# A change to a kernel

A Trainium2 kernel in Tile. Each change is traced through the code before it is run; then its result is given, and at the end why.

## The inputs

From the reference program:

~~~python
D_MODEL = 1024
BATCH = 1
SEQ = 1024
DEPTH = 1
DEC_BATCH = 8
DEC_SEQ = 4
PAST_LEN = 8192
PAGE_SIZE = 128
A_WIDTH = D_MODEL // 2
A_GROUPS = 4
A_GROUP_DIM = A_WIDTH // A_GROUPS
CHUNK = 128
B_HEADS = 8
HEAD_DIM = 64
B_WIDTH = B_HEADS * HEAD_DIM
KV_HEADS = 2
GQA = B_HEADS // KV_HEADS
BLOCK = 64
N_SELECT = 16
WINDOW = 512
CMP_HIDDEN = HEAD_DIM
N_KV_SLOTS = 6
N_PAGED_SLOTS = 4
QBLOCK = 128
D_FF = ((8 * D_MODEL // 3) + 127) // 128 * 128
CONV_W = 3
EPS = 1e-6
NEG = -1e30
FORCE_SCORE = 1e4
PAD_POS = -(2 ** 30)
KV_COLS = N_KV_SLOTS * KV_HEADS * HEAD_DIM
IN_COLS = 2 * A_WIDTH + B_WIDTH + KV_COLS + 3 * B_HEADS + 2 * D_MODEL
SPLIT_IDX = (2 * A_WIDTH, 2 * A_WIDTH + B_WIDTH, 2 * A_WIDTH + B_WIDTH + KV_COLS,
             2 * A_WIDTH + B_WIDTH + KV_COLS + 3 * B_HEADS)
kernel_name = "hybrid_gmlp_nsa_convffn_adaln_step"
~~~

The reference program's inputs, by name, type and shape:

~~~text
x_prompt: float32 [1, 1024, 1024]
x_sample: float32 [8, 4, 1024]
cache_kv: float32 [1, 640, 128, 4, 2, 64]
state_kv_win: float32 [1, 8, 512, 2, 2, 64]
state_ffn_conv: float32 [1, 8, 2, 5632]
page_table: int32 [8, 64]
c_prompt: float32 [1, 1024]
c_sample: float32 [8, 1024]
w_ada: float32 [1, 1024, 6144]
b_ada: float32 [1, 6144]
g_norm1: float32 [1, 1024]
w_in: float32 [1, 1024, 4376]
ln_v_g: float32 [1, 512]
ln_v_b: float32 [1, 512]
w_spatial: float32 [1, 4, 128, 128]
b_spatial: float32 [1, 4, 128]
cmp_pe: float32 [1, 2, 64, 64]
cmp_w1: float32 [1, 2, 64, 64, 64]
cmp_b1: float32 [1, 2, 64]
cmp_w2: float32 [1, 2, 64, 64]
cmp_b2: float32 [1, 2, 64]
w_branch_a: float32 [1, 512, 1024]
w_branch_b: float32 [1, 512, 1024]
w_out: float32 [1, 1024, 1024]
g_norm2: float32 [1, 1024]
w_up: float32 [1, 1024, 5632]
w_conv: float32 [1, 3, 5632]
b_conv: float32 [1, 5632]
w_down: float32 [1, 2816, 1024]
g_final: float32 [1024]
~~~

## The kernel

This version passes the check below. Parts that the changes do not touch are left out, as marked.

~~~python
from contextlib import ExitStack
import concourse.bass as bass
import concourse.tile as tile
from concourse import mybir
F32 = mybir.dt.float32
F32R = mybir.dt.float32r
BF = mybir.dt.bfloat16
I32 = mybir.dt.int32
AF = mybir.ActivationFunctionType
OP = mybir.AluOpType
AX = mybir.AxisListType
PSUM = bass.MemoryType.PSUM
R = 1056
NP = 1024
CH = ((0, 384), (384, 768), (768, 1056))
HR, HB = 528, 264
EPS = 1e-6
NEG = -1e30
AHEAD = 2
US = 2265
S2, S3 = 4, 2
EARLY = 8
TILES = (4, 5, 1, 6, 0, 7, 2, 3)
YP = (0, 1, 3, 5, 7), (2, 5)
VD = (0, 2, 4, 6, 8)
SCALE = {1: "dppd", 2: "ppddppdd"}
THIRD = (0, 1)
PAIRS = (0, 4, 1, 5, 2, 6, 3, 7) + tuple(range(8, 22))
class TP:
    count = 0
    def __init__(self, pool):
        self.pool = pool
    def __call__(self, shape, dt=F32, tag=None, bufs=None):
        TP.count += 1
        kw = {"name": f"t{TP.count}"}
        if tag is not None:
            kw["tag"] = tag
            kw["bufs"] = bufs
        return self.pool.tile(shape, dt, **kw)
    def release(self):
        self.pool.release()
def step_kernel(tc, A):
    nc = tc.nc
    sync, act, dve, pool, pe = nc.sync, nc.scalar, nc.vector, nc.gpsimd, nc.tensor
    spent = [0]
    def mm(out, lhsT, rhs, start, stop, skip=False):
        m, n = lhsT.shape[-1], rhs.shape[-1] if len(rhs.shape) == 2 else rhs.shape[-1] * rhs.shape[-2]
        spent[0] += n * m * 4 / 128 if lhsT.dtype == F32 else n
        return pe.matmul(out, lhsT, rhs, start=start, stop=stop, skip_group_check=skip)
    def turned_by(out, x):
        spent[0] += 240
        return pe.transpose(out, x, ident)
    def behind(ins):
        queue = ExitStack()
        for i in ins:
            queue.enter_context(tc.issue_after(i.ins))
        return queue
    def new_pool(name, side=None):
        kw = {} if side is None else {"side": side}
        return TP(tc.alloc_tile_pool(name=name, bufs=1, reuse_waits="tile", **kw))
    dram = TP(tc.alloc_tile_pool(name="dram", bufs=1, space=bass.MemoryType.DRAM))
    def psum_pool(n):
        return TP(tc.alloc_tile_pool(name=f"psum{n}", bufs=1, reuse_waits="tile", space=PSUM))
    psum = psum_pool(0)
    def pA():
        return psum([128, 512], F32, "A", 4)
    def pT():
        return psum([128, 512], F32, "T", 2)
    def pU():
        return psum([128, 512], F32, "U", 2)
    def pD():
        return psum([128, 2, 512], F32, "D", 2)
    def pM():
        return psum([128, 512], F32, "M", 4)
    C = new_pool("consts")
    C2 = new_pool("consts2", "right")
    S = new_pool("slots")
    NS = 24
    def slot(dt=F32):
        return S([128, R], dt, "S", NS)
# ... lines 81 to 111 left out
    def tmpi(shape, dt=F32):
        p, n = shape
        if room[0] % R + n > R:
            room[0] += -room[0] % R
        at = room[0]
        room[0] += n
        t = scratch[at // R][0:p, at % R:at % R + n]
        return t if dt == F32 else t.bitcast(dt)
    pi = tmpi([128, 1], I32)
    pool.iota(pi, pattern=[[0, 1]], base=0, channel_multiplier=1)
    ci = tmpi([128, 128], I32)
    pool.iota(ci, pattern=[[1, 128]], base=0, channel_multiplier=0)
    def part(shift, mask):
        a = tmpi([128, 1], I32)
        dve.tensor_scalar(a, pi, shift, mask, op0=OP.logical_shift_right, op1=OP.bitwise_and)
        f = tmpi([128, 1])
        dve.tensor_copy(f, a)
        return f
    def col(shift, mask, n=128):
        a = tmpi([128, n], I32)
        dve.tensor_scalar(a, ci[:, 0:n], shift, mask, op0=OP.logical_shift_right, op1=OP.bitwise_and)
        f = tmpi([128, n])
        dve.tensor_copy(f, a)
        return f
    p_t, p_b4, p_g, p_h = part(2, 3), part(5, 3), part(0, 3), part(4, 1)
    p_raw, p_q = part(0, 127), part(2, 31)
    c_q, c_j = col(2, 31), col(0, 3)
    grp = C2([128, 128])
    dve.tensor_scalar(grp, c_q, p_q, None, op0=OP.is_equal)
# ... lines 141 to 156 left out
    dve.tensor_scalar(old_win, old_win, -1.0, -NEG, op0=OP.add, op1=OP.mult)
    c_b4, c_t = col(5, 3), col(2, 3)
    c_bt = tmpi([128, 128])
    dve.tensor_scalar(c_bt, c_b4, 4.0, None, op0=OP.mult)
# ... lines 161 to 166 left out
    head01 = C2([128, 8])
    c_raw = col(0, 127)
    dve.tensor_scalar(head01, c_raw[:, 0:8], p_head, None, op0=OP.is_equal)
    tri32 = C2([128, 32])
# ... lines 171 to 174 left out
    W = new_pool("weights", "right")
    wq, RAWS = sync, 4
    R1 = new_pool("r1", "right")
    R0 = new_pool("r0")
    hblk = R1([32, 2, 64])
    pool.memset(hblk, 1.0)
    pool.affine_select(out=hblk, in_=hblk, pattern=[[-16, 2], [0, 64]], compare_op=OP.is_ge,
                       fill=0.0, base=0, channel_multiplier=1)
    pool.affine_select(out=hblk, in_=hblk, pattern=[[16, 2], [0, 64]], compare_op=OP.is_ge,
                       fill=0.0, base=15, channel_multiplier=-1)
    cT = R0([128, 8, 9])
    sync.dma_start(cT, A["cT"])
    X = R0([128, 8, R])
    xs = [X[:, k] for k in range(8)]
    def x_load(c):
        a, b = CH[c]
        for k in (0, 4):
            sync.dma_start(X[:, k:k + 4, a:b], A["xT"][k:k + 4, :, a:b].rearrange("k p r -> p k r"))
    x_load(0)
    bada = C2([128, 48])
# ... lines 195 to 198 left out
    dve.memset(sc, 0.0)
    th = R0([128, 8, 9])
    act.activation(th, cT, AF.Tanh, scale=0.5)
    dve.tensor_scalar(th, th, 0.5, 0.5, op0=OP.mult, op1=OP.add)
    dve.tensor_tensor(sc[:, :, 0:9], th, cT, op=OP.mult)
    mod = C([128, 48, 9])
    WP = 524
    def ada_load(ch, raw, per, queue):
        tiles = []
        for p0 in range(0, 8, per):
            t = raw()
            queue.dma_start(t, A["w_ada"][ch][:, p0 * 512:(p0 + per) * 512])
            tiles.append(t)
        return tiles
    def ada_chunk(ch, tiles, per, own, bank, bank2):
        ps = bank()
# ... lines 215 to 221 left out
        pt = bank2()
        v = pt[:, 0:64].rearrange("p (f c) -> p f c", c=16)
        for f in range(4):
            mm(v[:, f, 0:9], modev[:, f * 128:(f + 1) * 128], rep[:, 0:9], True, True)
        dve.tensor_tensor(mod[:, ch * 4:ch * 4 + 4], v[:, :, 0:9],
                          bada[:, ch * 4:ch * 4 + 4, None].to_broadcast([128, 4, 9]), op=OP.add)
    def mod_scale(which, norm, f=0, n=8):
        m = C([128, n, 9])
        dve.tensor_scalar(m, mod[:, which * 8 + f:which * 8 + f + n], 1.0, None, op0=OP.add)
        dve.tensor_tensor(m, m, g123[:, norm, f:f + n, None].to_broadcast([128, n, 9]), op=OP.mult)
        return m
    def row_sums(pv, ts):
        w = ts[0].shape[1]
        for i in range(-(-w // 128)):
            n = min(128, w - 128 * i)
            for k, t in enumerate(ts):
                m = mm(pv[0:n, i:i + 1], t[:, 128 * i:128 * i + n], ones, k == 0, k == len(ts) - 1)
        return m
    def rstd_rows(acc, a, b, pv=None):
# ... lines 241 to 255 left out
        for i in range(nt):
            n = min(128, w - 128 * i)
            m2 = pe.transpose(pr[:, 128 * i:128 * i + n], y[0:n, i:i + 1].to_broadcast([n, 128]), ident[0:n, 0:n])
        return pr[:, 0:w], m1, m2
    roots = []
    def newton_rsqrt(v, n):
        y = C([128, n], F32, f"rs_y{n}", 3)
        t = C([128, n], F32, f"rs_t{n}", 3)
        act.activation(t, v, AF.Sqrt)
        dve.reciprocal(y, t)
        dve.tensor_tensor(t, y, v, op=OP.mult)
        dve.scalar_tensor_tensor(t, t, -0.5, y, op0=OP.mult, op1=OP.mult)
        roots.append(dve.scalar_tensor_tensor(y, t, 1.5, y, op0=OP.add, op1=OP.mult))
        return y
    def modulate(t, f, scale, shift, a, b, eng=dve):
        e = min(b, NP) - a
        act.activation(t[:, 0:e], t[:, 0:e], AF.Identity, scale=scale[:, f, 0:1], bias=shift[:, f, 0:1])
        if b > NP:
            ts = t[:, e:b - a].rearrange("p (b t) -> p b t", t=4)
            eng.tensor_tensor(ts, ts, scale[:, f, 1:9, None].to_broadcast([128, 8, 4]), op=OP.mult)
            eng.tensor_tensor(ts, ts, shift[:, f, 1:9, None].to_broadcast([128, 8, 4]), op=OP.add)
    def split(t, hi, lo):
        act.copy(hi, t)
        dve.tensor_tensor(lo, t, hi.bitcast(F32), op=OP.subtract)
    RB = R0([128, R])
    def x_stats(c):
        a, b = CH[c]
        sq = [R0([128, 384], F32, "sq", 8)[:, 0:b - a] for k in range(8)]
        for k in range(8):
            act.activation(sq[k], xs[k][:, a:b], AF.Square)
            if k:
                dve.tensor_tensor(sq[0], sq[0], sq[k], op=OP.add)
        pv = pT()
        row_sums(pv, sq[0:1])
        act.copy(RB[:, a:b], rstd_rows(None, a, b, pv)[0])
    def x_mult(c):
        a, b = CH[c]
        for k in range(8):
            (pool if k % 3 == 2 else dve).tensor_tensor(xs[k][:, a:b], xs[k][:, a:b], RB[:, a:b], op=OP.mult)
    def wload(src, n):
        raw = W([128, WP], F32, "raw", RAWS)[:, 0:n]
        wq.dma_start(raw, src)
        hi = W([128, WP], F32R, "hi", 4)[:, 0:n]
        lo = W([128, WP], F32R, "lo", 4)[:, 0:n]
        split(raw, hi, lo)
        return hi, lo
    def rows_weights(ch):
        return [wload(A["w_rows"][ch][:, p0 * 262:(p0 + 2) * 262], 524) for p0 in range(0, 8, 2)]
    half = lambda: slot()[:, 0:1024]
    def ada_early(chunks):
        for ch in chunks:
            for _ in ada_chunk(ch, early[ch], 2, lambda: slot()[:, 0:512], pU, pT):
                pass
    early = {ch: ada_load(ch, half, 2, sync) for ch in (2, 3)}
    wr = rows_weights(2)
    for c in (1, 2):
        x_load(c)
    early |= {ch: ada_load(ch, half, 2, sync) for ch in (0, 1)}
    x_stats(0)
    x_mult(0)
    ada_early((2, 3))
    for c in (1, 2):
        x_stats(c)
        x_mult(c)
    ptab = C2([8, 64], I32)
    act.dma_start(ptab, A["pt"])
    dve.tensor_scalar(ptab, ptab, 0, 639, op0=OP.max, op1=OP.min)
    w1s = [slot() for _ in range(4)]
    for i in range(4):
        sync.dma_start(w1s[i][:, 0:1024], A["w1"][:, i * 8:(i + 1) * 8].rearrange("p d c -> p (d c)"))
    pec = R1([128, 32, 2])
    act.dma_start(pec, A["pe"])
    w2 = C2([128, 2, 64])
    dve.memset(w2, 0.0)
    for s in range(2):
        act.dma_start(w2[64 * s:64 * s + 64, s], A["w2"][64 * s:64 * s + 64])
    b1 = C2([128, 1])
    act.dma_start(b1, A["b1"])
    b2k = C2([128, 1])
    for h in range(2):
        act.dma_start(b2k[64 * h:64 * h + 64], A["b2"][0:64])
    b2v = C2([128, 2, 64])
    act.dma_start(b2v, bass.AP(tensor=A["b2"].tensor, offset=A["b2"].offset + 64, ap=[[0, 128], [0, 2], [1, 64]]))
    wq = act
    A1 = [mod_scale(1, 0, f, 4) for f in (0, 4)]
    B1 = mod[:, 0:8]
    hh = [slot(F32R) for _ in range(8)]
    hl = [slot(F32R) for _ in range(8)]
    def scaled_tile(k, a, b):
        t, hi = xs[k][:, a:b], hh[k][:, a:b]
        col = A1[k // 4][:, k % 4, 0:1]
        act.activation(hi, t, AF.Copy, scale=col)
        dve.scalar_tensor_tensor(hl[k][:, a:b], t, col, hi.bitcast(F32), op0=OP.mult, op1=OP.subtract)
    def h_tile(k, a, b):
        t = xs[k][:, a:b]
        e = min(b, NP) - a
        if k % 3 == 1:
            act.activation(t[:, 0:e], t[:, 0:e], AF.Identity, scale=A1[k // 4][:, k % 4, 0:1], bias=B1[:, k, 0:1])
        else:
            dve.tensor_scalar(t[:, 0:e], t[:, 0:e], A1[k // 4][:, k % 4, 0:1], B1[:, k, 0:1], op0=OP.mult, op1=OP.add)
        if b > NP:
            ts = t[:, e:b - a].rearrange("p (b t) -> p b t", t=4)
            dve.tensor_tensor(ts, ts, A1[k // 4][:, k % 4, 1:9, None].to_broadcast([128, 8, 4]), op=OP.mult)
            dve.tensor_tensor(ts, ts, B1[:, k, 1:9, None].to_broadcast([128, 8, 4]), op=OP.add)
        hi = act.copy(hh[k][:, a:b], t)
        return hi, (pool if k % 3 == 2 else dve).tensor_tensor(hl[k][:, a:b], t, hh[k][:, a:b].bitcast(F32),
                                                                 op=OP.subtract)
    def weights_t(src, K):
        hi, lo = [], []
        for p0 in range(0, K, 4):
            n = min(4, K - p0)
            a, b = wload(src[:, p0 * 128:(p0 + n) * 128], n * 128)
            for i in range(n):
                hi.append(a[:, i * 128:(i + 1) * 128])
                lo.append(b[:, i * 128:(i + 1) * 128])
        return hi, lo
    def products(w, xh, xl, a, b, evac, behind=(), bank=pA):
        ps = bank()[:, 0:b - a]
        K = len(xh)
        for k in reversed(range(K)):
            with ExitStack() as queue:
                for step, ins in behind:
                    if K - 1 - k >= step:
                        queue.enter_context(tc.issue_after(ins.ins))
                mm(ps, w[0][k], xh[k][:, a:b], k == K - 1, False)
                mm(ps, w[0][k], xl[k][:, a:b], False, False)
                mm(ps, w[1][k], xh[k][:, a:b], False, k == 0)
        evac(a, b, ps)
    def dense(src, K, xh, xl, evac, load_weights=weights_t):
        w = load_weights(src, K)
        for a, b in CH:
            products(w, xh, xl, a, b, evac)
    def after(t):
        dve.tensor_copy(t[0:1, 0:1], G[0:1, 6, 12:13])
        return t
    G = C2([128, 9, 24])
    vs_new = C2([128, 256])
    dve.memset(vs_new, 0.0)
    def rows(ch, steps=[(tt, k) for tt in range(9) for k in range(8)]):
        hi, lo = [], []
        for a, b in wr:
            for i in range(2):
                hi.append(a[:, i * 262:(i + 1) * 262])
                lo.append(b[:, i * 262:(i + 1) * 262])
        banks = {}
        for tt, k in steps:
            n = 128 if tt < 8 else 32
            c0 = tt * 128
            x0 = min(c0, R - 128)
            if k == 0:
                banks[tt] = pA()[:, 0:262]
            ps = banks[tt]
            mm(ps, hh[k][:, x0:x0 + 128], hi[k], k == 0, False)
            mm(ps, hh[k][:, x0:x0 + 128], lo[k], False, False)
            mm(ps, hl[k][:, x0:x0 + 128], hi[k], False, k == 7)
            if k < 7:
                continue
            ps = ps[c0 - x0:128]
            if ch != 2 or tt == 8:
                dve.tensor_copy(G[0:n, tt, 6 * ch:6 * ch + 6], ps[:, 256:262])
            if ch < 2:
                if ch == 0 and tt in VD:
                    dve.tensor_copy(vn[tt][:, ch * 256:(ch + 1) * 256], ps[:, 0:256])
                else:
                    act.copy(vn[tt][:, ch * 256:(ch + 1) * 256], ps[:, 0:256])
                if ch == 1:
                    act.activation(vn[tt], vn[tt], AF.Gelu_apprx_tanh)
                continue
            if ch == 2 and tt < 8:
                unshifted.append(R0([128, 384], F32, "sq", 8)[:, 0:262])
                act.copy(unshifted[-1], ps)
                continue
            rk = R1([128, 256], F32, "rk", 3)[0:n]
            act.copy(rk, ps[:, 0:256])
            pool.dma_start(A["o_rows"][ch - 2][c0:c0 + n], rk)
            if ch == 3 and tt == 8:
                dve.tensor_copy(vs_new[0:32], rk)
    unshifted = []
    def shift_rows():
        bh, bl = R1([128, 8], F32R), R1([128, 8], F32R)
        split(B1[:, :, 0], bh, bl)
        ps = pA()[:, 0:262]
        for k in range(8):
            a, b = wr[k // 2]
            c = 262 * (k % 2)
            hi, lo = (t[:, k:k + 1].to_broadcast([128, 128]) for t in (bh, bl))
            mm(ps, hi, a[:, c:c + 262], k == 0, False)
            mm(ps, hi, b[:, c:c + 262], False, False)
            mm(ps, lo, a[:, c:c + 262], False, k == 7)
        for tt, rk in enumerate(unshifted):
            dve.tensor_tensor(rk, rk, ps, op=OP.add)
            dve.tensor_copy(G[:, tt, 12:18], rk[:, 256:262])
            pool.dma_start(A["o_rows"][0][128 * tt:128 * tt + 128], rk[:, 0:256])
            v = rk[:, 0:256].rearrange("p (s h e d) -> p s h e d", s=2, h=2, e=2)
            for be in range(2):
                for dh in range(2):
                    (dve if dh else pool).tensor_copy(
                        xb[64 * dh:64 * dh + 64, :, :, 2 * tt + be, :].rearrange("p d s h -> p s h d"),
                        v[64 * be:64 * be + 64, :, :, dh, :])
    LATE = 9
    KC, VC = slot(), slot()
    kc_of = lambda b: KC[:, b * 128:(b + 1) * 128]
    vc_of = lambda b: VC[:, b * 128:(b + 1) * 128]
    def w1(d, s):
        return w1s[d // 8][:, (d % 8) * 128 + 64 * s:(d % 8) * 128 + 64 * s + 64]
    b1t = C2([128, 1])
    pages, starts, freed = ([], [], []), [], {}
    def load_pages(items, after=None, share=(1, 4, 6), depth=2):
        for n in range(0, len(items), 4):
            i = items[n][2]
            own = 2 if share == "pool" and n == 12 else int(len(starts) % 8 in share) if share != "pool" else 0
            queue, kind = ((sync, mybir.EngineType.SP), (act, mybir.EngineType.Activation),
                           (pool, mybir.EngineType.Pool))[own]
            before = pages[own]
            def load():
                return nc.values_load_multi_w_load_instructions(
                    ptab[i // 64:i // 64 + 1, i % 64:i % 64 + 4], engines=[kind],
                    min_val=0, max_val=639, skip_runtime_bounds_check_because="the table was clamped on chip")[1]
            with ExitStack() as order:
                if len(before) >= depth:
                    order.enter_context(tc.issue_after(before[-depth].ins))
# ... lines 477 to 479 left out
            for (dst, src, _), r in zip(items[n:n + 4], rs):
                d = queue.dma_start(dst, src[bass.ds(r, 1)].rearrange("g p c -> p (g c)"))
            before.append(d)
            starts.append(d)
    hidden = []
    paged = {}
    def compress_load(n):
        b, half = n // 2, n % 2
        home = "b" if n >= LATE and n % 2 else "a"
        st = (R2B if home == "b" else PG)([128, 32, 256], F32, "st", 1)
        load_pages([(st[:, i], A["pcmp"], b * 64 + half * 32 + i) for i in range(32)], freed.get(home),
                   () if n == 5 else (1, 4, 6))
        paged[n] = st, home
    def compress(n):
        if n not in paged:
            compress_load(n)
        st, home = paged.pop(n)
        ps = pU()
        for d in range(32):
            for s in range(2):
                m = mm(ps[64 * s:64 * s + 64, 0:128], w1(d, s),
                       st[:, :, s * 128 + 4 * d:s * 128 + 4 * d + 4], d == 0, d == 31)
            if d == 0 and hidden:
                compress_end(m)
        return n, ps, home
    def compress_act(n, ps, home):
        g = small(128, "pa", 3).rearrange("p (h c) -> p h c", h=2) if n == 15 else PG([128, 2, 64], F32, "g", 1)
        freed[home] = act.activation(g.rearrange("p h n -> p n h"), ps[:, 0:128].rearrange("p (n h) -> p n h", h=2),
                                     AF.Gelu_apprx_tanh, bias=b1t)
        hidden.append((n, g))
    def compress_end(m=None, bank=None):
        n, g = hidden.pop()
        b, half = n // 2, n % 2
        q0 = 64 * half
        pt = (bank or (pT if n >= 14 else pU))()
        with behind([m] if m else []):
            for h in range(2):
                mm(pt[64 * h:64 * h + 64, 0:64], w2[:, 0], g[:, h], True, True)
            for h in range(2):
                mm(pt[q0:q0 + 64, 64 + 64 * h:128 + 64 * h], g[:, h], w2[:, 1], True, True)
        with tc.high_priority() if n >= 14 else ExitStack():
            dve.tensor_scalar(kc_of(b)[:, 64 * half:64 * half + 64], pt[:, 0:64], b2k, None, op0=OP.add)
            dve.tensor_tensor(vc_of(b)[q0:q0 + 64], pt[q0:q0 + 64, 64:192],
                              b2v[q0:q0 + 64].rearrange("p h d -> p (h d)"), op=OP.add)
    last = []
    xc = R1([128, 32, 2, 33])
    xb = xc[:, :, :, 0:32].rearrange("p d s (n h) -> p d s n h", h=2)
    pool.tensor_copy(xc[:, :, :, 32], pec)
    for c in range(3):
        for k in range(8):
            scaled_tile(k, CH[c][0], min(CH[c][1], NP))
        rows(2, [(tt, k) for h in (range(4), range(4, 8)) for tt in range(3 * c, min(3 * c + 3, 8)) for k in h])
    ada_early((0, 1))
    for c in (2, 0, 1):
        with behind(last):
            for k in range(8):
                last = h_tile(k, *CH[c])
        if c == 2:
            shift_rows()
            rows(2, [(8, k) for k in range(8)])
    R0.release()
    PG = new_pool("pages")
    with behind(last):
        wr = rows_weights(3)
    rows(3)
    wr = rows_weights(0)
    first = compress(0)
    kcb = C2([128, 2, 16])
    dve.memset(kcb, 0.0)
    vcb = C2([128, 4, 128])
    dve.memset(vcb, 0.0)
    ps = pU()
    for d in range(32):
        for s in range(2):
            mm(ps[64 * s:64 * s + 64, 0:33], w1(d, s), xc[:, d, s], d == 0, d == 31)
    dve.tensor_tensor(b1t, ps[:, 32:33], b1, op=OP.add)
    gp = R1([128, 32])
    act.activation(gp.rearrange("p (h n) -> p n h", h=2), ps[:, 0:32].rearrange("p (n h) -> p n h", h=2),
                   AF.Gelu_apprx_tanh, bias=b1t)
    pt = pT()
    for h in range(2):
        mm(pt[64 * h:64 * h + 64, 0:16], w2[0:64, 0], gp[0:64, 16 * h:16 * h + 16], True, True)
    for h in range(2):
        dve.tensor_scalar(kcb[64 * h:64 * h + 64, h], pt[64 * h:64 * h + 64, 0:16],
                          b2k[64 * h:64 * h + 64], None, op0=OP.add)
    pt = pT()
    mm(pt[0:32, 0:64], gp[64:128], w2[64:128, 1], True, True)
    vt = R1([32, 64])
    dve.tensor_tensor(vt, pt[0:32, 0:64], b2v[0:32, 0], op=OP.add)
    for j in range(4):
        dve.tensor_tensor(vcb[32 * j:32 * j + 32, j].rearrange("p (h d) -> p h d", h=2),
                          vt[:, None, :].to_broadcast([32, 2, 64]), hblk, op=OP.mult)
    compress_act(*first)
    R1.release()
    RV = new_pool("rv", "right")
    RV2 = new_pool("rv2", "right")
    vn = [RV([128, 512]) for _ in range(8)] + [RV([32, 512])]
    lng = after(RV2([128, 512], F32, "sg", 2))
    lnb = after(RV2([128, 512], F32, "sg", 2))
    sync.dma_start(lng, bass.AP(tensor=A["ln"].tensor, offset=A["ln"].offset, ap=[[0, 128], [1, 512]]))
    sync.dma_start(lnb, bass.AP(tensor=A["ln"].tensor, offset=A["ln"].offset + 512, ap=[[0, 128], [1, 512]]))
    wspf = after(RV2([128, 512]))
    wsp = wspf.rearrange("p (g t) -> p g t", g=4)
    sync.dma_start(wsp, A["wspT"])
    pool.affine_select(out=wsp, in_=wsp, pattern=[[0, 4], [1, 128]], compare_op=OP.is_ge,
                       fill=0.0, base=0, channel_multiplier=-1)
    bspf = after(RV2([128, 512]))
    bsp = bspf.rearrange("p (g t) -> p g t", g=4)
    sync.dma_start(bsp, bass.AP(tensor=A["b_sp"].tensor, offset=A["b_sp"].offset,
                                ap=[[0, 128], [128, 4], [1, 128]]))
    wsp4 = RV2([32, 4, 4])
    for b in range(8):
        sync.dma_start(wsp4[4 * b:4 * b + 4], A["wspT"][0:4, :, 0:4])
    wsps = RV2([32, 4, 8, 4])
    for g in range(4):
        dve.tensor_tensor(wsps[:, g], wsp4[:, g, None, :].to_broadcast([32, 8, 4]),
                          tri32[0:32].rearrange("p (b t) -> p b t", t=4), op=OP.mult)
    rows(0)
    wr = rows_weights(1)
    compress_act(*compress(1))
    rows(1)
    compress_act(*compress(2))
    mv = RV2([128, 9, 2])
    dve.memset(mv, 1.0)
    for tt in range(9):
        n = 128 if tt < 8 else 32
        st = RV2([128, 6], F32, "bn", 2)[0:n]
        dve.bn_stats(st, vn[tt])
        dve.bn_aggr(mv[0:n, tt], st)
    vv = C2([128, 9])
    dve.tensor_scalar(vv, mv[:, :, 1], EPS, None, op0=OP.add)
    y = newton_rsqrt(vv, 9)
    for tt in range(9):
        n = 128 if tt < 8 else 32
        dve.tensor_scalar(vn[tt], vn[tt], mv[0:n, tt, 0:1], y[0:n, tt:tt + 1],
                          op0=OP.subtract, op1=OP.mult)
        dve.tensor_tensor(vn[tt], vn[tt], lng[0:n], op=OP.mult)
        dve.tensor_tensor(vn[tt], vn[tt], lnb[0:n], op=OP.add)
    sync.dma_start(A["o_vch"], vn[8])
    act.activation(G[:, 0:8], G[:, 0:8], AF.Tanh, scale=0.5)
    act.activation(G[0:32, 8], G[0:32, 8], AF.Tanh, scale=0.5)
    dve.tensor_scalar(G[:, 0:8], G[:, 0:8], 0.5, 0.5, op0=OP.mult, op1=OP.add)
    dve.tensor_scalar(G[0:32, 8], G[0:32, 8], 0.5, 0.5, op0=OP.mult, op1=OP.add)
    sig_d = dram([16, 128, R])
    stored = []
    def merge_gate(j, sg):
        dense(A["w_t"][10 + j], 8, hh, hl,
              lambda a, b, ps, sg=sg: act.activation(sg[:, a:b], ps, AF.Tanh, scale=0.5))
        dve.tensor_scalar(sg, sg, 0.5, 0.5, op0=OP.mult, op1=OP.add)
        stored.append(pool.dma_start(sig_d[j], sg))
        return sg
    ya_d = dram([4, 128, R])
    for j in range(4):
        u = slot()
        dense(A["w_t"][j], 8, hh, hl,
              lambda a, b, ps, u=u: act.activation(u[:, a:b], ps, AF.Gelu_apprx_tanh))
        for s in range(3):
# ... lines 637 to 651 left out
            pool.tensor_tensor(uc, uc, tmp[:, 0:w], op=OP.mult)
        sync.dma_start(ya_d[j], u)
        if j % 2:
            compress_act(*compress(3 + j // 2))
# ... lines 656 to 658 left out
    QB = C2([128, 8, 2, 4, 4])
    dve.memset(QB, 0.0)
    k_new = C2([128, 2, 32])
    def query(j):
        q = slot()
        dense(A["w_t"][4 + j], 8, hh, hl,
              lambda a, b, ps, t=q: act.mul(t[:, a:b], ps, 0.125))
        for h in range(2):
            dve.tensor_copy(QB[64 * h:64 * h + 64, :, h, :, j],
                            q[64 * h:64 * h + 64, NP:R].rearrange("p (b t) -> p b t", t=4))
        pool.dma_start(q_d[j], q)
    kr_of = []
    def key(j):
        kr = slot()
        kr_of.append(kr)
        dense(A["w_t"][8 + j], 8, hh, hl, lambda a, b, ps, t=kr: act.copy(t[:, a:b], ps))
        dve.tensor_copy(k_new[:, j], kr[:, NP:R])
        pool.dma_start(A["o_k"][j], kr)
        if j == 1:
            for b in range(8):
                pool.dma_start(A["o_wsk"][b][:, 508:512], kr[:, NP + 4 * b:NP + 4 * b + 4])
    GR = C2([128, 2, 3])
    GS = C2([128, 8])
    MB = C2([128, 8, 32])
    YCW = C2([128, 2, 128])
    def small(w, tag, bufs):
        return C2([128, w], F32, tag, bufs)
    def blocks(gr, bank):
        pt = bank()
# ... lines 688 to 694 left out
        ps = bank()
# ... lines 696 to 698 left out
        nm = small(1, "ps", 3)
        dve.tensor_reduce(nm, ps[:, 0:128], axis=AX.X, op=OP.max, negate=True)
        p = small(128, "pa", 3)
        su = small(1, "ps", 3)
        act.activation(p, ps[:, 0:128], AF.Exp, bias=nm, accum_out=su)
        r = small(1, "ps", 3)
        dve.tensor_scalar(r, su, 1e-30, None, op0=OP.max)
        dve.reciprocal(r, r)
        dve.tensor_scalar(p, p, r, None, op0=OP.mult)
        yield US * 6
        pt = bank()
        mm(pt[:, 0:4], rep, g4, True, True)
        dve.tensor_copy(GS[:, 4 * gr:4 * gr + 4], pt[:, 0:4])
        pt = bank()
        mm(pt[:, 0:128], grp, p, True, True)
        MA = small(128, "pa", 3)
# ... lines 715 to 717 left out
        m8 = small(8, "m8", 2)
        dve.max(m8, wk)
        dve.match_replace(wk, m8, wk, -1.0)
        m8 = small(8, "m8", 2)
        dve.max(m8, wk)
        dve.memset(m8[:, 5:8], -5.0)
        dve.match_replace(wk, m8, wk, -1.0)
        dve.tensor_scalar(wk, wk, 0.0, NEG, op0=OP.is_ge, op1=OP.mult)
        pt = bank()
        pe.transpose(pt[:, 0:128], p, ident)
        pct = small(128, "pa", 3)
        act.copy(pct, pt[:, 0:128])
        yield US * 8
        pt = bank()
# ... lines 732 to 742 left out
        pt = bank()
# ... lines 744 to 765 left out
    KX = new_pool("kx", "right")
    R3 = new_pool("r3", "right")
    KH, KL = [], []
    def key_tiles(j):
        k0, k1 = slot(F32R), slot(F32R)
        l0, l1 = slot(F32R), KX([128, NP], F32R) if j else slot(F32R)
        f = kr_of[j][:, 0:NP]
        for h, k, l in ((0, k0, l0), (1, k1, l1)):
            own, other = slice(64 * h, 64 * h + 64), slice(64 - 64 * h, 128 - 64 * h)
            act.copy(k[own, 0:NP], f[own])
            act.copy(k[other, 0:NP], f[own])
            dve.tensor_tensor(l[own, 0:NP], f[own], k[own, 0:NP].bitcast(F32), op=OP.subtract)
            dve.tensor_copy(l[other, 0:NP], l[own, 0:NP].bitcast(F32))
        KH.append((k0, k1))
        KL.append((l0, l1))
    def queries(i, l):
        c0 = 128 * i
        qs = slot(F32R)
        dve.tensor_copy(qs[0:1, 0:1], l[0:1, 0:1].bitcast(F32))
        for j in range(4):
            q = qt[j][:, c0:c0 + 128]
            for h in range(2):
                own, other = slice(64 * h, 64 * h + 64), slice(64 - 64 * h, 128 - 64 * h)
                c = (4 * h + j) * 128
                act.copy(qs[own, c:c + 128], q[own])
                dve.tensor_tensor(qs[other, c:c + 128], q[own], qs[own, c:c + 128].bitcast(F32), op=OP.subtract)
        return qs
    key_tiles(0)
# ... lines 794 to 797 left out
    VV = [slot(), slot()]
# ... lines 799 to 810 left out
    def page_buffer():
        n = len(uses)
        uses.append(None)
        assert n < 4 or uses[n - 4] is not None
        return n, R3S([128, 4, 4, 256], F32, f"st{n % 4}", 1), uses[n - 4] if n >= 4 else None
    YS = R3([128, 8, 32])
    near = {}
    def near_scores(gr):
        use, st, _ = page_buffer()
# ... lines 820 to 825 left out
        ps = pM()
# ... lines 827 to 829 left out
        pt = pM()
# ... lines 831 to 843 left out
    def near_turn(gr):
        use, wv, s = near[gr]
        pst = R3([128, 640], F32, "pst", 2)
        pt = pM()
        for k in range(4):
            turned_by(pt[:, 128 * k:128 * k + 128], s[:, 128 * k:128 * k + 128])
        act.copy(pst[:, 0:512], pt)
        pt = pM()
        turned_by(pt[0:32, 0:128], s[:, 512:544])
        pool.memset(pst[:, 512:640], 0.0)
        dve.tensor_copy(pst[0:32, 512:640], pt[0:32, 0:128])
        near[gr] = use, wv, pst
# ... lines 856 to 866 left out
        pt = pM()
# ... lines 868 to 876 left out
        use, st, after = page_buffer()
# ... lines 878 to 887 left out
        ps = pM()
# ... lines 889 to 895 left out
    def sel_turn(n, s):
        pst = R3([128, 640], F32, "pst", 2)
        pt = pM()
        for k in range(4):
            turned_by(pt[:, 128 * k:128 * k + 128], s[:, 128 * k:128 * k + 128])
        dve.tensor_copy(pst[:, 0:512], pt)
        if n % 4 == 0:
            pt = pM()
            turned_by(pt[0:32, 0:128], s[:, 512:544])
            pool.memset(pst[:, 512:544], 0.0)
            dve.tensor_copy(pst[0:32, 512:544], pt[0:32, 0:32])
        return pst
    def sel_values(n, use, st, pst):
        b, u = n // 4, n % 4
        po = pM()
        for k in range(4):
            for c in range(4):
                mm(po[32 * c:32 * c + 32, 0:128], pst[:, 128 * k + 32 * c:128 * k + 32 * c + 32],
                   st[:, c, k, 128:256], k == 0, k == 3 and not (u == 0 and c == 0))
        if u == 0:
            mm(po[0:32, 0:128], pst[:, 512:544], vs_new[:, 0:128], False, True)
        o = R3([128, 128], F32, "ou", 7)
        uses[use] = act.copy(o, po[:, 0:128])
        sel_state[b][2].append(o)
# ... lines 920 to 926 left out
        pt = pM()
# ... lines 928 to 931 left out
        act.activation(f, nm4, AF.Exp, scale=-1.0, bias=nM)
# ... lines 933 to 937 left out
        pt = pM()
# ... lines 939 to 947 left out
        pt = pM()
# ... lines 949 to 951 left out
    def ada_late():
        ch = next(ada_next)
        use, st, _ = page_buffer()
        st = st.rearrange("p a b c -> p (a b c)")
        for p0 in (0, 2048):
            sync.dma_start(st[:, p0:p0 + 2048], A["w_ada"][ch][:, p0:p0 + 2048])
        part = ada_chunk(ch, [st], 8, lambda: R3([128, 544], F32, "su", 2)[:, 0:512], pM, pM)
        uses[use] = next(part)
        return part
    def v_of(kt, branch, h):
        c0 = (kt % 4) * 256 + branch * 128 + 64 * h
        return VV[kt // 4][:, c0:c0 + 64]
# ... lines 964 to 968 left out
        ps = pM()
# ... lines 970 to 987 left out
        pt = pM()
# ... lines 989 to 994 left out
    def span_of(i, branch):
        first = max(0, i - 4) if branch else 0
        return first, i + 1 - first
    def scores(n, branch, heads):
# ... lines 999 to 1002 left out
        ps = pD()
        L = 128 * nk
# ... lines 1005 to 1018 left out
        P = slot()
# ... lines 1020 to 1031 left out
    def attend(n):
        if n >= len(units):
            return []
        i, _ = units[n]
        state[n] = R3([128, 2, 2], F32, "m4", 4), R3([128, 2, 2], F32, "s4a", 4), {}
        return [lambda b=b, hs=hs: scores(n, b, hs) for b in range(2) for hs in (((0,), (1,)) if i >= 4 else ((0, 1),))]
# ... lines 1038 to 1040 left out
        i, _ = units[n]
        probs = state[n][2]
        def group(parts):
            pt = pM()
            c = 0
            for branch, h, k, w in parts:
                for b in range(k, k + w):
                    turned_by(pt[:, c:c + 128], probs[branch, h][:, 128 * b:128 * b + 128])
                    c += 128
            c = 0
            for branch, h, k, w in parts:
                (act.copy if w > 2 else dve.tensor_copy)(probs[branch, h][:, 128 * k:128 * (k + w)], pt[:, c:c + 128 * w])
                c += 128 * w
# ... lines 1054 to 1069 left out
    def norm(n):
        i, j = units[n]
        s4 = state[n][1]
        dve.reciprocal(s4, s4)
        dve.tensor_tensor(s4, s4, G[:, i, 8:24].rearrange("p (b h g) -> p b h g", b=2, h=2)[:, :, :, j], op=OP.mult)
        f = R3([128, 256], F32, "f4", 1)
        pool.tensor_copy(f.rearrange("p (b h d) -> p b h d", b=2, h=2), s4[:, :, :, None].to_broadcast([128, 2, 2, 64]))
        state[n] += f,
    def values(n):
        i, j = units[n]
        _, _, probs, f = state.pop(n)
# ... lines 1081 to 1097 left out
    def later(steps, wait):
        pending.append([spent[0] + wait, steps])
    def advance(p):
        wait = next(p[1], None)
        if wait is None:
            pending.remove(p)
        else:
            p[0] = spent[0] + wait
    def one_more():
        for p in list(pending):
            if p[0] <= spent[0]:
                advance(p)
    def deal():
        nonlocal m
        one_more()
        if begin is not None and m < 33 and spent[0] >= max(begin + m * every, turned_at[0] + US * 1.2 if m else 0):
            m += 1
            sel_step(m - 1)
    def hurry():
        advance(min(pending, key=lambda p: p[0]))
    held, turned, turned_at = {}, {}, [0]
# ... lines 1119 to 1129 left out
            def turning():
                turned[m] = sel_turn(m, held[m][2])
                turned_at[0] = spent[0]
                yield from ()
            later(turning(), US * 3)
    UNIT, SEL = 1504, 6400
# ... lines 1136 to 1138 left out
    def ya_load():
        for i in (0, 2):
            use, st, _ = page_buffer()
            st = st.rearrange("p a b c -> p (a b c)")[:, 0:2 * R].rearrange("p (j r) -> p j r", r=R)
            sync.dma_start(st, ya_d[i:i + 2].rearrange("j p r -> p j r"))
            ya.extend([st[:, 0], st[:, 1]])
            uses[use] = ()
        use, st, _ = page_buffer()
        st = st.rearrange("p a b c -> p (a b c)").rearrange("p (m c) -> p m c", c=512)
        sync.dma_start(st, A["w_ba"].rearrange("m p c -> p m c"))
        return st
    def ya_split(j):
        a, l = slot(F32R), slot(F32R)
        split(ya[j], a, l)
        ah.append(a)
        al.append(l)
    def near_turning(gr):
        near_turn(gr)
        yield from ()
# ... lines 1158 to 1204 left out
        def ending():
            compress_end(None, pM)
            yield from ()
# ... lines 1208 to 1248 left out
    W = new_pool("weights3", "right")
    def raw_load(src, late=lambda t: t):
        t = late(W([128, 512], F32, "raw", 6))[:, 0:src.shape[1]]
        sync.dma_start(t, src)
        return t
    def weights(src, K, late=lambda t: t):
        w = [], []
        for k in range(0, K, 4):
            hi, lo = parts(raw_load(src[:, 128 * k:128 * min(k + 4, K)], late))
            w[0].extend(hi)
            w[1].extend(lo)
        return w
    def parts(x):
        n = x.shape[1]
        hi, lo = (W([128, 512], F32R, tag, 4)[:, 0:n] for tag in ("hi", "lo"))
        split(x, hi, lo)
        return [[t[:, c:c + 128] for c in range(0, n, 128)] for t in (hi, lo)]
# ... lines 1266 to 1279 left out
        def evac(a, b, ps, t=t, m=m):
            ins = dve.tensor_tensor(t[:, a:b], t[:, a:b], ps, op=OP.mult)
            pool.tensor_tensor(t[:, a:b], ma[m][:, a:b], t[:, a:b], op=OP.add)
            late.append(lambda: split(t[:, a:b], mh[m][:, a:b], ml[m][:, a:b]))
            if len(late) > 1:
                with tc.issue_after(ins.ins):
                    late.pop(0)()
# ... lines 1287 to 1289 left out
    def residual(x, f, gate, a, b, ps, base):
        e = min(b, NP)
        dve.scalar_tensor_tensor(x[:, a:e], ps[:, 0:e - a], gate[:, f, 0:1], base[:, a:e], op0=OP.mult, op1=OP.add)
        if b > NP:
            t = C([128, 8, 4], F32, "rt", 2)
            dve.tensor_tensor(t, ps[:, NP - a:R - a].rearrange("p (b t) -> p b t", t=4),
                              gate[:, f, 1:9, None].to_broadcast([128, 8, 4]), op=OP.mult)
            dve.tensor_tensor(x[:, NP:R].rearrange("p (b t) -> p b t", t=4),
                              base[:, NP:R].rearrange("p (b t) -> p b t", t=4), t, op=OP.add)
    def squares(acc, x, a, b, eng=dve):
        if acc is None:
            acc = N2([128, 384], F32, "acc", 2)[:, 0:b - a]
            act.activation(acc, x, AF.Square)
            return acc
        sq = N2([128, 384], F32, "sq", 2)[:, 0:b - a]
        act.activation(sq, x, AF.Square)
        eng.tensor_tensor(acc, acc, sq, op=OP.add)
        return acc
# ... lines 1308 to 1315 left out
    BS = [slot(F32R) for _ in range(8)]
    def h2_tile(k, rb, a, b, eng=dve):
        t = hr[k][:, a:b]
        dve.tensor_tensor(t, x1[k][:, a:b], rb, op=OP.mult)
        modulate(t, k, A2, B2, a, b, eng)
        e = min(b, HR)
        if e > a:
            split(hr[k][:, a:e], BS[k][:, a:e], BS[k][:, HR + a:HR + e])
# ... lines 1324 to 1343 left out
    RU = 1074
# ... lines 1345 to 1348 left out
    copied = []
    def half_products(w, x, banks, behind=(), start=True):
        steps = list(behind)
        for c in range(2):
# ... lines 1353 to 1362 left out
    def up_tile():
        up = R5B([128, RU], F32, "up", 3)
        pool.memset(up[:, 0:2], 0.0)
        return up
    def sample_of(t):
        return t[:, 1026:RU].rearrange("p (b t) -> p b t", t=6)[:, :, 2:6]
    def pieces(up, half):
        if half == 0:
            return [(up[:, 2 + HB * c:2 + HB * c + HB], c, 0, HB) for c in range(2)]
        return [(up[:, 2 + HR:2 + HR + HB], 0, 0, HB), (up[:, 2 + HR + HB:2 + NP], 1, 0, NP - HR - HB),
                (sample_of(up), 1, NP - HR - HB, 32)]
    def by4(t, n):
        return t.rearrange("p (b t) -> p b t", t=4) if n == 32 else t
    def conv(n, up):
        us = up[:, 1026:RU].rearrange("p (b t) -> p b t", t=6)
        copied.append(pool.tensor_copy(cout[:, n, 0:2], up[:, 1024:1026]))
        pool.tensor_copy(cout[:, n, 2:18].rearrange("p (b t) -> p b t", t=2), us[:, :, 4:6])
        acc = R5B([128, RU], F32, "acc", 2)
        w = RU - 2
        act.activation(acc[:, 0:w], up[:, 0:w], AF.Identity, scale=cw[:, n, 0:1], bias=cw[:, n, 3:4])
        dve.scalar_tensor_tensor(acc[:, 0:w], up[:, 1:1 + w], cw[:, n, 1:2], acc[:, 0:w], op0=OP.mult, op1=OP.add)
        dve.scalar_tensor_tensor(acc[:, 0:w], up[:, 2:2 + w], cw[:, n, 2:3], acc[:, 0:w], op0=OP.mult, op1=OP.add)
        return acc
    def first_products(j, behind=()):
        t = slot()
        X = [pA(), pA()]
        for i in range(2):
            half_products([w[4 * i:4 * i + 4] for w in early[j]], BS[4 * i:4 * i + 4], X,
                          behind[1:] if i else behind[0:1], not i)
            for c in range(2):
                act.copy(t[:, HR * i + HB * c:HR * i + HB * c + HB], X[c][:, 0:HB])
        return t
# ... lines 1395 to 1401 left out
        def add_up():
            eng = pool if j else dve
            eng.tensor_tensor(s1, a21, a22, op=OP.add)
            eng.tensor_tensor(s2, s1, a11, op=OP.subtract)
            eng.tensor_tensor(s3, a11, a21, op=OP.subtract)
            eng.tensor_tensor(s4, a12, s2, op=OP.subtract)
# ... lines 1408 to 1410 left out
    def pair(j, cst, raws, sums, add_up, begun=None):
# ... lines 1412 to 1416 left out
        def product(w, x, X, start=True):
            half_products(parts(w), x, X, (), start)
        def add(up, half, banks, other):
            for o, c, c0, n in pieces(up, half):
                dve.tensor_tensor(o, by4(banks[c][:, c0:c0 + n], n), other(c, c0, n), op=OP.add)
        def part_of(t, off):
            return lambda c, c0, n: by4(t[:, off + HB * c + c0:off + HB * c + c0 + n], n)
        def half_of(up):
            return lambda c, c0, n: sample_of(up) if n == 32 else up[:, 2 + HR + HB * c + c0:2 + HR + HB * c + c0 + n]
        S, Z = [pT(), pT()], [pU(), pU()]
        if begun is None:
            X = [pA(), pA()]
# ... lines 1429 to 1446 left out
        else:
# ... lines 1448 to 1455 left out
            else:
                S, Z = Z, S
# ... lines 1458 to 1461 left out
            if j == 0:
                Z = [pT(), pT()]
                product(s1, T1, Z)
            add(ug, 1, Z, u3)
            X = [pA(), pA()]
# ... lines 1467 to 1479 left out
    def windows(n):
        with tc.issue_after(copied[-1].ins):
            pool.dma_start(A["o_wsk"][n][:, 0:508], A["wk"][n][:, 4:512])
            pool.dma_start(A["o_wsv"][n][0:508], A["wv"][n][4:512])
    b1 = lambda k: hr[k][:, 0:HR]
    b2 = lambda k: hr[k][:, HR:R]
    T4, B22, F = [], [], []
    def turned(x, t):
        act.copy(t[:, 0:HR], x)
        dve.tensor_tensor(t[:, HR:R], x, t[:, 0:HR].bitcast(F32), op=OP.subtract)
        return t
    def sums_of(k):
        h2_tile(k, *done)
        h2_tile(4 + k, *done)
        f = slot()
        F.append((f[:, 0:HR], f[:, HR:R]))
        dve.tensor_tensor(F[k][0], b2(4 + k), b2(k), op=OP.subtract)
        dve.tensor_tensor(F[k][1], F[k][0], b1(k), op=OP.add)
        turned(F[k][1], T2[k])
# ... lines 1499 to 1514 left out
        dve.tensor_tensor(b2(k), b2(k), b1(k), op=OP.subtract)
# ... lines 1516 to 1522 left out
        end = pair(j, *(pair_weights(j) if j else loaded[0]), begun[j] if j < len(begun) else None)
# ... lines 1524 to 1526 left out
    def late(t):
        if not ff[0]:
            dve.tensor_copy(t[0:1, 0:1], end.bitcast(F32)[0:1, 0:1])
        return t
    done = None
    ff = [[], [], []]
    def ff_pair(c):
        (a, b), k0 = CH[c], len(ff[c])
        w = b - a
        for k in (k0, k0 + 1):
            home = (0 if k < 6 else 1, 2 if k < 6 else 0 if k < 16 else 1, 0 if k < 6 else 1 if k < 16 else 2)[c]
            t = R6([128, 768], F32R, "ff", 16) if home == 1 else R6B([128, 768], F32R, "ff", 6) if home else slot(F32R)
            hi, lo = t[:, 0:w], t[:, 384:384 + w]
            sync.dma_start(lo.bitcast(F32), ff_d[k][:, a:b])
            split(lo.bitcast(F32), hi, lo)
            ff[c].append((hi, lo))
    def down_weights(m, k0, n):
        wd[m].extend(zip(*weights(A["w_down"][m][:, 128 * k0:128 * (k0 + n)], n, late)))
    def down(m, f, ps, k0, k1, behind=()):
        for k in range(k0, k1):
            with ExitStack() as queue:
                for step, ins in behind:
                    if k >= step:
                        queue.enter_context(tc.issue_after(ins.ins))
                mm(ps, wd[m][k][0], f[k][0], k == 0, False)
                mm(ps, wd[m][k][0], f[k][1], False, False)
                mm(ps, wd[m][k][1], f[k][0], False, k == 21)
    def y_tile(m, rb, a, b, row=None):
        if m in YP[a == CH[2][0]]:
            pool.tensor_tensor(x1[m][:, a:b], x1[m][:, a:b], rb, op=OP.mult)
        else:
            dve.scalar_tensor_tensor(x1[m][:, a:b], x1[m][:, a:b], g123[:, 2, m:m + 1], rb if row is None else row, op0=OP.mult, op1=OP.mult)
        (act if m % 2 and a == CH[2][0] else sync).dma_start(A["o_y"][m][:, a:b], x1[m][:, a:b])
# ... lines 1560 to 1633 left out
def layouts(np, i):
# ... lines 1635 to 1645 left out
    def stat(a):
        K, M = a.shape
        return a.reshape(K // 128, 128, M // 128, 128).transpose(2, 1, 0, 3).reshape(M // 128, 128, K)
    f["w_t"] = stat(wt)
    rows = []
# ... lines 1651 to 1679 left out
_OUTS = {
# ... lines 1681 to 1683 left out
def kernel(**inputs):
# ... lines 1685 to 1690 left out
    for k, a in arrays.items():
        args[k] = nc.dram_tensor(k, a.shape, mybir.dt.from_np(a.dtype), kind="ExternalInput").ap()
    for k, s in _OUTS.items():
        args[k] = nc.dram_tensor(k, s, F32, kind="ExternalOutput").ap()
# ... lines 1695 to 1698 left out
    rows, kt = r["o_rows"], r["o_k"]
# ... lines 1700 to 1710 left out
~~~

## The check

Each version is built for the chip and then run in the instruction-level simulator with its race detector on. The run must end, and the outputs must be finite and agree with the reference within bounds. A version can fail by a data race, a semaphore race, a deadlock, NaN or inf, wrong values, a read of memory that it has not written, or a refusal by the build. The simulator fills memory that was never written with NaN and refuses most reads of bytes that still belong to an earlier tile. Tile gives a tile its slot at its first write; tiles of one tag take their slots in the order in which the code first writes them, while other ready work may be reordered; a deadlock over slots is found when the kernel is built.

## Change 1, to the kernel above

~~~diff
--- before.py
+++ after.py
@@ -280,7 +280,7 @@
     RB = R0([128, R])
     def x_stats(c):
         a, b = CH[c]
-        sq = [R0([128, 384], F32, "sq", 8)[:, 0:b - a] for k in range(8)]
+        sq = [R0([128, 384], F32, "sq", 4)[:, 0:b - a] for k in range(8)]
         for k in range(8):
             act.activation(sq[k], xs[k][:, a:b], AF.Square)
             if k:
@@ -314,29 +314,6 @@
     x_stats(0)
     x_mult(0)
     ada_early((2, 3))
-    for c in (1, 2):
-        x_stats(c)
-        x_mult(c)
-    ptab = C2([8, 64], I32)
-    act.dma_start(ptab, A["pt"])
-    dve.tensor_scalar(ptab, ptab, 0, 639, op0=OP.max, op1=OP.min)
-    w1s = [slot() for _ in range(4)]
-    for i in range(4):
-        sync.dma_start(w1s[i][:, 0:1024], A["w1"][:, i * 8:(i + 1) * 8].rearrange("p d c -> p (d c)"))
-    pec = R1([128, 32, 2])
-    act.dma_start(pec, A["pe"])
-    w2 = C2([128, 2, 64])
-    dve.memset(w2, 0.0)
-    for s in range(2):
-        act.dma_start(w2[64 * s:64 * s + 64, s], A["w2"][64 * s:64 * s + 64])
-    b1 = C2([128, 1])
-    act.dma_start(b1, A["b1"])
-    b2k = C2([128, 1])
-    for h in range(2):
-        act.dma_start(b2k[64 * h:64 * h + 64], A["b2"][0:64])
-    b2v = C2([128, 2, 64])
-    act.dma_start(b2v, bass.AP(tensor=A["b2"].tensor, offset=A["b2"].offset + 64, ap=[[0, 128], [0, 2], [1, 64]]))
-    wq = act
     A1 = [mod_scale(1, 0, f, 4) for f in (0, 4)]
     B1 = mod[:, 0:8]
     hh = [slot(F32R) for _ in range(8)]
@@ -344,8 +321,8 @@
     def scaled_tile(k, a, b):
         t, hi = xs[k][:, a:b], hh[k][:, a:b]
         col = A1[k // 4][:, k % 4, 0:1]
-        act.activation(hi, t, AF.Copy, scale=col)
-        dve.scalar_tensor_tensor(hl[k][:, a:b], t, col, hi.bitcast(F32), op0=OP.mult, op1=OP.subtract)
+        m = act.activation(hi, t, AF.Copy, scale=col)
+        return m, dve.scalar_tensor_tensor(hl[k][:, a:b], t, col, hi.bitcast(F32), op0=OP.mult, op1=OP.subtract)
     def h_tile(k, a, b):
         t = xs[k][:, a:b]
         e = min(b, NP) - a
@@ -407,7 +384,7 @@
             ps = banks[tt]
             mm(ps, hh[k][:, x0:x0 + 128], hi[k], k == 0, False)
             mm(ps, hh[k][:, x0:x0 + 128], lo[k], False, False)
-            mm(ps, hl[k][:, x0:x0 + 128], hi[k], False, k == 7)
+            end = mm(ps, hl[k][:, x0:x0 + 128], hi[k], False, k == 7)
             if k < 7:
                 continue
             ps = ps[c0 - x0:128]
@@ -422,7 +399,7 @@
                     act.activation(vn[tt], vn[tt], AF.Gelu_apprx_tanh)
                 continue
             if ch == 2 and tt < 8:
-                unshifted.append(R0([128, 384], F32, "sq", 8)[:, 0:262])
+                unshifted.append(R0([128, 262], F32, "un", 8))
                 act.copy(unshifted[-1], ps)
                 continue
             rk = R1([128, 256], F32, "rk", 3)[0:n]
@@ -430,6 +407,7 @@
             pool.dma_start(A["o_rows"][ch - 2][c0:c0 + n], rk)
             if ch == 3 and tt == 8:
                 dve.tensor_copy(vs_new[0:32], rk)
+        return end
     unshifted = []
     def shift_rows():
         bh, bl = R1([128, 8], F32R), R1([128, 8], F32R)
@@ -521,15 +499,42 @@
             dve.tensor_scalar(kc_of(b)[:, 64 * half:64 * half + 64], pt[:, 0:64], b2k, None, op0=OP.add)
             dve.tensor_tensor(vc_of(b)[q0:q0 + 64], pt[q0:q0 + 64, 64:192],
                               b2v[q0:q0 + 64].rearrange("p h d -> p (h d)"), op=OP.add)
+    ptab = C2([8, 64], I32)
+    act.dma_start(ptab, A["pt"])
+    dve.tensor_scalar(ptab, ptab, 0, 639, op0=OP.max, op1=OP.min)
+    w1s = [slot() for _ in range(4)]
+    for i in range(4):
+        dve.tensor_copy(w1s[i][0:1, 0:1], mod[0:1, 7, 0:1])
+        sync.dma_start(w1s[i][:, 0:1024], A["w1"][:, i * 8:(i + 1) * 8].rearrange("p d c -> p (d c)"))
+    pec = R1([128, 32, 2])
+    act.dma_start(pec, A["pe"])
+    w2 = C2([128, 2, 64])
+    dve.memset(w2, 0.0)
+    for s in range(2):
+        act.dma_start(w2[64 * s:64 * s + 64, s], A["w2"][64 * s:64 * s + 64])
+    b1 = C2([128, 1])
+    act.dma_start(b1, A["b1"])
+    b2k = C2([128, 1])
+    for h in range(2):
+        act.dma_start(b2k[64 * h:64 * h + 64], A["b2"][0:64])
+    b2v = C2([128, 2, 64])
+    act.dma_start(b2v, bass.AP(tensor=A["b2"].tensor, offset=A["b2"].offset + 64, ap=[[0, 128], [0, 2], [1, 64]]))
+    wq = act
     last = []
     xc = R1([128, 32, 2, 33])
     xb = xc[:, :, :, 0:32].rearrange("p d s (n h) -> p d s n h", h=2)
     pool.tensor_copy(xc[:, :, :, 32], pec)
     for c in range(3):
+        if c:
+            with behind(last):
+                x_stats(c)
+                x_mult(c)
         for k in range(8):
-            scaled_tile(k, CH[c][0], min(CH[c][1], NP))
-        rows(2, [(tt, k) for h in (range(4), range(4, 8)) for tt in range(3 * c, min(3 * c + 3, 8)) for k in h])
-    ada_early((0, 1))
+            last = scaled_tile(k, CH[c][0], min(CH[c][1], NP))
+        end = rows(2, [(tt, k) for h in (range(4), range(4, 8)) for tt in range(3 * c, min(3 * c + 3, 8)) for k in h])
+        if c:
+            with behind([end]):
+                ada_early((c - 1,))
     for c in (2, 0, 1):
         with behind(last):
             for k in range(8):
~~~

### Trace

1. Hunks in order.
 - `x_stats`: tag "sq" in R0 goes from 8 to 4 buffers.
 - Removed block: `x_stats`/`x_mult` for c = 1, 2, and the loads of ptab, w1s, pec, w2, b1, b2k, b2v, and `wq = act`.
 - `scaled_tile` returns its ACT and DVE instructions.
 - `rows` keeps `end`, the last matmul, and returns it.
 - `unshifted` moves from "sq" to a new tag "un", [128, 262], 8 buffers, in R0.
 - The small loads reappear after `compress_end`, with a new `dve.tensor_copy(w1s[i][0:1, 0:1], mod[0:1, 7, 0:1])`.
 - The loop over c now runs `x_stats(c)`/`x_mult(c)` behind `last`. It also runs `ada_early((c - 1,))` behind `end`, inside the loop for c = 1 and 2. Touched: tags S (24), T, U, A; tile `mod`.

2. Does "sq" with 4 buffers still fit the way the tiles are used? Eight tiles are named, but each is first written by its own Square. sq[0..3] take the slots. sq[k] for k ≥ 1 dies at `dve.tensor_tensor(sq[0], sq[0], sq[k])`. sq[4] needs the slot of sq[1], freed by the k = 1 add, which needs only sq[0] and sq[1]. sq[7] follows sq[4]. sq[0] lives until `row_sums`. At most sq[0] plus three are live, so this makes progress.

3. "un": all eight tiles live until `shift_rows`, with 8 buffers. The last matmul's result is [128, 262], and `rk[:, 256:262]` is inside it. Space per partition: before 8·1536 = 12288 bytes; now 4·1536 + 8·1056 = 14592, with 1048 padded to a multiple of 32. Growth is about 2.3 KB; the total cannot be formed from printed lines.

4. Moved names: are any read before their new definition? `load_pages` reads ptab and `compress` reads w1s, but only when called, and the first call is `compress(0)` after `R0.release()`. `pec` is used by `pool.tensor_copy(xc[:, :, :, 32], pec)`, after its load. `wq` is read in `wload`; between the old and new place of `wq = act` no `wload` runs. `rows(2)` uses `wr` from the earlier call. `last = []` precedes the loop, and `behind(last)` is entered only for c ≥ 1, where `last` is the pair from `scaled_tile(7)`. The return names resolve.

5. The new tensor_copy: who has written `mod[:, 7]`? `ada_chunk(ch)` writes `mod[:, ch * 4:ch * 4 + 4]`. By that line only chunks 2 and 3 have been traced, which gives columns 8 to 15. Column 7 belongs to chunk 1, traced at c = 2. `mod = C([128, 48, 9])` has no printed fill. Dependencies follow program order, so this copy does not wait for chunk 1; the later write waits for the copy. It reads bytes nobody wrote. The value lands in `w1s[i][0:1, 0:1]` and the DMA replaces it, but the read itself is a fault if the simulator is reached.

6. Does the S tag still fit? Old order of first writes, counting tiles with long lives: chunks 2, 3 take 8 (4 tiles each, per = 2), freed by `ada_early((2, 3))`. Chunks 0, 1 take 8. Then w1s take 4, then hh and hl take 16. The sum 8 + 4 + 16 = 28 exceeds NS = 24, yet that version passes. Resolution: in the old code `ada_early((0, 1))` carried no edge. Its first matmuls over the loaded tiles need a U bank, and `sc` is ready early. Such ready work may be scheduled before the `rows` matmuls, freeing the 4 tiles of chunk 0 and making 24 enough. The body of `ada_chunk` is partly left out; its use in `ada_late`, where the first yield marks the end of the page's use, agrees with this reading.

7. New order. hh and hl are now named before w1s, but slots go by first write. The w1s copies are traced before the first `scaled_tile`, so the order is: chunks 0, 1 (8 DMA-written tiles), w1s (4), then hh0, hl0, hh1, hl1, ... . The tiles of chunks 2, 3 and their own slots are released by then. 24 − 8 − 4 = 12 slots remain, which hold hh0/hl0 through hh5/hl5. hh6 needs a release.

8. Who can release one?
 - w1s: read by `compress` and the prefix matmuls, all traced later; compress(0) additionally needs U and PG after R0 is released.
 - hh0 to hl5: read by `rows(2)` at c = 0 but also at c = 1, 2 and by later dense products, so they are not released at c = 0.
 - Chunks 0, 1: read by `ada_early((0,))` and `ada_early((1,))`.

9. Can the chunk 0 reads still run early, as in step 6? The change wraps them: `with behind([end]): ada_early((c - 1,))`. `issue_after` gives each TensorE instruction in the block an edge to `end`. For chunk 0, `end` is the last matmul of `rows(2, ...)` at c = 1, with tt = 5 and k = 7. That matmul reads hh[7] and hl[7]. hh[7] is first written by `scaled_tile(7)` at c = 0, and its slot comes after hh6's in the tag's order. Cycle: hh6's slot waits for a chunk 0 tile's release; that release waits for the chunk 0 TensorE work; this waits for `end`; `end` waits for hh[7], which comes behind hh6.

10. Could the unseen part of `ada_chunk` read its tiles without TensorE? `own` is `slot()[:, 0:512]`, same tag. An ACT or DVE move of the tiles into such a slot would be a first write traced after hh and hl, so it would queue behind hh6 too. The products that end in `ps = bank()` are the natural readers and carry the edge. Chunk 1 is worse off, with its `end` at c = 2.

11. Remaining places. `x_stats(1)` behind `last` needs `scaled_tile(7)` at c = 0, so it sits inside the same blockage. The DVE copy's operands are both SBUF, [1, 1], legal. The A banks at c = 0: three tt values against 4 buffers, fine.

12. Ranking. Two faults stand. The slot cycle needs 28 slots out of 24 with the one early release now barred; it holds on every schedule and is found while the kernel is built. The unwritten `mod[0:1, 7]` read would be met only in the simulator, which such a build does not reach. The forecast is a deadlock over tag S, with the unwritten read as the fallback.

Verdict before the run: it deadlocks (chance of passing: 4 in 100).

### Result

The version deadlocked.

~~~text
DeadlockException: Deadlock detected!
Tile t83_381 (needed by I-439, InstActivation from kernel.py::324) is waiting for a slot of tag 'S' of pool 'slots' (bufs=24); all of that tag's slots are held by t100_401, t101_402, t102_403, t48_269, t49_271, t50_273, t51_275, t52_277, t53_279, t54_281, t55_283, t77_375, t78_376, t79_377, t80_378, t81_379, t82_380, t85_383, t86_384, t87_385, t88_386, t89_387, t90_388, t99_400.
If the tiles on a line above must be live at the same time, raise bufs= for their tag or give some of them another tag.
  line 1700, in kernel: with tile.TileContext(nc, schedule_with_timeline_sim=True) as tc:
~~~

## Trying a fix

Step 9 found this cycle: t83_381 is hh[6] (I-439, line 324); holders are t48_269 to t55_279 (chunks 0, 1), t77_375 to t82_380 and t85_383 to t90_388 (hh, hl), t99_400 to t102_403 (w1s). Writing w1s after the loop also cures step 5.

~~~diff
--- before.py
+++ after.py
@@ -503,8 +503,4 @@
     act.dma_start(ptab, A["pt"])
     dve.tensor_scalar(ptab, ptab, 0, 639, op0=OP.max, op1=OP.min)
-    w1s = [slot() for _ in range(4)]
-    for i in range(4):
-        dve.tensor_copy(w1s[i][0:1, 0:1], mod[0:1, 7, 0:1])
-        sync.dma_start(w1s[i][:, 0:1024], A["w1"][:, i * 8:(i + 1) * 8].rearrange("p d c -> p (d c)"))
     pec = R1([128, 32, 2])
     act.dma_start(pec, A["pe"])
@@ -536,4 +532,8 @@
             with behind([end]):
                 ada_early((c - 1,))
+    w1s = [slot() for _ in range(4)]
+    for i in range(4):
+        dve.tensor_copy(w1s[i][0:1, 0:1], mod[0:1, 7, 0:1])
+        sync.dma_start(w1s[i][:, 0:1024], A["w1"][:, i * 8:(i + 1) * 8].rearrange("p d c -> p (d c)"))
     for c in (2, 0, 1):
         with behind(last):
~~~

Eight chunk tiles and sixteen hh and hl tiles fill exactly 24 slots. Each `own` slot, and then w1s, likely follows the release of chunk tiles by matmuls that can now run. The copies read column 7 after chunk 1 wrote it. The margin is zero, and it rests on left-out lines of `ada_chunk` writing `own` only after those matmuls. R0's growth of 2304 bytes is the other risk; both look moderate. Chance of passing: 85 in 100.

The patched version passed the check.

The patched version passed, so both the slot cycle and the unwritten read are gone; it was not run on a chip. The last chunk tile that the message lists is t55_283, not t55_279 as written before the run. The patch cures both, yet gives up the early start of the `w1` loads, as the change's own copies of `mod[0:1, 7, 0:1]` ask. The forecast about `own` guessed at left-out lines, and the pass agrees with it. Raising `NS` to 28 is untested and would leave the unwritten read.

## Why change 1 failed

Slots of a tag go in the order of first writes, as the check states, so a wait for a slot closes a cycle when the tiles' last readers are fenced behind work that needs a later slot. In the starting kernel `ada_early((0, 1))` carried no edge to `end`, so it could likely run early and free tiles.

The second fault has its own rule: a read takes what the writes traced before it left. A marker copy of `mod[0:1, 7, 0:1]` has to be traced after `ada_early((1,))`.

On a chip. The build stops while the instructions are being ordered, so no program exists and nothing reaches a chip.

The trace in hindsight. The trace's forecast was right, for the real cause: steps 7 and 8 give the holders, and step 9 decides it. One detail of step 9 is false: `end` is `mm(ps, hl[k][:, x0:x0 + 128], hi[k], False, k == 7)`, where `hi` holds weights from `wr`, so it reads `hl[7]` but not `hh[7]`. The cycle stands, since the first write of `hl[7]` also comes after that of `hh[6]`. Steps 6 and 10 rested on the left-out body of `ada_chunk`; the message settles that chunk 0's tiles were still held, while the early release in the starting kernel stays likely. Step 5's unwritten read never came to a run. The patched version does not have it, since its copies are traced after chunk 1 has written columns 4 to 7.

To carry over. When a change fences the last readers of tiles behind an instruction with `issue_after`, count the tag's slots held up to that instruction, and check whether it needs a tile whose first write queues for one of the slots those readers would free.
